# A change to a kernel

A Trainium2 kernel in raw Bass. Each change is traced through the code before it is run; then its result is given, and at the end why.

## The inputs

From the reference program:

~~~python
D_MODEL = 1024
BATCH = 1
SEQ = 128
DEPTH = 4
DEC_BATCH = 1
DEC_SEQ = 256
PAST_LEN = 128
GRID_W = 64
N_MIXERS = 3
N_GMLP_LAYERS = (DEPTH + 2) // 3
N_SSD_LAYERS = (DEPTH + 1) // 3
N_HGRN_LAYERS = DEPTH // 3
ALPHA = (2.0 * DEPTH) ** 0.25
BETA = (8.0 * DEPTH) ** -0.25
LN_EPS = 1e-5
GMLP_CHUNK = 128
GMLP_WIDTH = 2 * D_MODEL
GMLP_GROUPS = 8
GMLP_GROUP_DIM = GMLP_WIDTH // GMLP_GROUPS
SSD_INNER = 2 * D_MODEL
SSD_HEADDIM = 64
SSD_HEADS = SSD_INNER // SSD_HEADDIM
SSD_GROUPS = 4
SSD_STATE = 128
SSD_CONV = 3
SSD_CHUNK = 128
SSD_CONV_DIM = SSD_INNER + 2 * SSD_GROUPS * SSD_STATE
SSD_IN_DIM = SSD_INNER + SSD_CONV_DIM + 2 * SSD_HEADS
HGRN_HEADS = 8
HGRN_KDIM = 128
HGRN_VDIM = D_MODEL // HGRN_HEADS
HGRN_KW = HGRN_HEADS * HGRN_KDIM
HGRN_VW = HGRN_HEADS * HGRN_VDIM
HGRN_CHUNK = 64
HGRN_IN_DIM = 3 * HGRN_KW + 2 * HGRN_VW
N_EXPERTS = 16
N_EXPERT_GROUPS = 4
EXPERTS_PER_GROUP = N_EXPERTS // N_EXPERT_GROUPS
TOP_K = 2
D_EXPERT = 256
~~~

The reference program's inputs, by name, type and shape:

~~~text
x_prompt: float32 [1, 128, 1024]
x_sample: float32 [1, 256, 1024]
state_ssd: float32 [1, 1, 2, 32, 64, 128]
state_hgrn: float32 [1, 1, 2, 8, 128, 128]
c: float32 [1, 1024]
c_ctx: float32 [1024]
w_mod: float32 [4, 1024, 6144]
b_mod: float32 [4, 6144]
ln_g: float32 [4, 2, 1024]
ln_b: float32 [4, 2, 1024]
gmlp_w_in: float32 [2, 1024, 4096]
gmlp_ln_g: float32 [2, 2048]
gmlp_ln_b: float32 [2, 2048]
gmlp_w_s: float32 [2, 8, 128, 128]
gmlp_b_s: float32 [2, 8, 128]
gmlp_w_out: float32 [2, 2048, 1024]
ssd_w_in: float32 [1, 1024, 5184]
ssd_conv_w: float32 [1, 3, 3072]
ssd_conv_b: float32 [1, 3072]
ssd_dt_bias: float32 [1, 2, 32]
ssd_a_log: float32 [1, 2, 32]
ssd_d_skip: float32 [1, 32]
ssd_norm_g: float32 [1, 2048]
ssd_w_out: float32 [1, 2048, 1024]
hgrn_w_in: float32 [1, 1024, 5120]
hgrn_lb_logits: float32 [4, 2, 1024]
hgrn_norm_g: float32 [1, 128]
hgrn_w_out: float32 [1, 1024, 1024]
moe_w_router: float32 [1024, 16]
moe_b_router: float32 [16]
moe_w_gu: float32 [4, 16, 1024, 512]
moe_w_down: float32 [4, 16, 256, 1024]
~~~

## The kernel

This version passes the check below. Parts that the changes do not touch are left out, as marked.

~~~python
import math
from contextlib import ExitStack
import concourse.bass as bass
import numpy as np
from concourse import mybir
F32 = mybir.dt.float32
F32R = mybir.dt.float32r
U32 = mybir.dt.uint32
I32 = mybir.dt.int32
BF16 = mybir.dt.bfloat16
ALU = mybir.AluOpType
ACT = mybir.ActivationFunctionType
AX = mybir.AxisListType
P = 128
D = 1024
KD = D // P
# ... lines 17 to 23 left out
GW = 2 * D
# ... lines 25 to 32 left out
SUB = 1024
RAW = 4
RING = 8
SPL = 4
# ... lines 37 to 43 stand in the diff
COLS = [("bmod", DEPTH * 48), ("lng", DEPTH * 16), ("lnb", DEPTH * 16), ("glng", 32), ("glnb", 32),
        ("convw", 72), ("convb", 24), ("dskip", 16), ("sng", 16), ("lbl", 64), ("hng", 1), ("cond", 16),
        ("dtb", 64), ("alog", 64), ("brout", 16), ("gkey", NG), ("ekey", NE)]
COL, _at = {}, 0
# ... lines 48 to 51 left out
def moe_mods(l):
    n = MODC - 2 * MOD_GROUP
    return {j * STEPS // n: j for j in range(n)} if l + 1 < DEPTH else {}
def moe_order(l):
    mods, order = moe_mods(l), []
    for s in range(STEPS):
        order += [("A", s), ("B", s)] + ([("M", mods[s])] if s in mods else []) + ([("D", s - 1)] if s else [])
    return order + [("D", STEPS - 1)]
def stream_plan():
    places, rows, wide = {}, [], []
    def part(name, n, k=KD, w=False):
        for _ in range(n):
# ... lines 64 to 70 stand in the diff
        if kind == "gmlp":
            for c in range(8):
                part(("mod", 0), 0 if l else V_MODS[c], 0)
                part((l, "v"), 1)
            part((l, "u"), 8)
        elif kind == "ssd":
            part((l, "dt"), 1); part((l, "xs"), 12); part((l, "z"), 8)
        else:
            part((l, "q"), 4)
            for c in range(8):
                part(("mod", l), 1 if c < MOD_GROUP else 0, 0)
                part((l, "f"), 1)
            part((l, "i"), 4); part((l, "g"), 4)
            outs, k = 4, KD
        for c in range(outs):
            for owner, _ in out_mods(l, c, outs):
                part(("mod", owner), 1, 0)
            part((l, "out"), 1, k)
        for what, _ in moe_order(l):
            part(("mod", l + 1) if what == "M" else (l, what), 1, 0 if what == "M" else -1, True)
    return places, rows, ring_slots(wide)
def ring_slots(wide):
    slots, fills, before, held, count, narrow, i = [], [], [], {}, [0] * RING, 0, 0
# ... lines 94 to 106 left out
def out_mods(l, c, outs):
    todo = ([(l, MODC - MOD_GROUP + j) for j in range(MOD_GROUP)] if l % 3 < 2 else []) + \
           ([(l + 1, j) for j in range(MOD_GROUP)] if l + 1 < DEPTH else [])
# ... lines 110 to 117 left out
def trunk(nc, A, O):
    places, chunk_rows, (slot_of, fill_of, held_before) = stream_plan()
    NCHUNK = len(chunk_rows)
    NSUB = 2 * NCHUNK
    order_of = [s for s in range(NSUB) if chunk_rows[s // 2] > 0]
    nth = [0]
# ... lines 124 to 129 stand in the diff
    with ctx:
        def sem(name):
            return ctx.enter_context(nc.semaphore(name))
        place = [0]
        limit = 53200 * 4
# ... lines 135 to 144 left out
        ring = at("ring", [P, RING, 2 * SUB], F32, place[0])
# ... lines 146 to 155 left out
        ident = fixed("ident", [P, P])
# ... lines 157 to 159 left out
        cond = fixed("cond_s", [P, KD, 2])
# ... lines 161 to 163 left out
        def ar(name, shape, dt=F32, kb=0.0):
            return at(name, shape, dt, AR + int(kb * KB))
# ... lines 166 to 174 left out
        AR = place[0]
        sq = ar("ln_sq", [P, KD, T], F32, 0)
        h32 = ar("h32", [P, KD, T], F32, 12)
# ... lines 178 to 183 stand in the diff
        gws = ar("gws", [P, 8, P], F32, 72)
        gu = ar("gu", [P, 4, T], F32, 76)
        gat = ar("gat", [P, T], F32, 82)
# ... lines 187 to 194 left out
        thi = at("thi", [P, NT, D], F32R, hoff)
        tlo = at("tlo", [P, NT, D], F32R, hoff + 4 * KD * T)
        iota = ar("iota", [P, NW * P], F32, 36)
        ohi = ar("ohi", [P, NW, D], F32R, 0)
        olo = ar("olo", [P, NW, D], F32R, 24)
# ... lines 200 to 248 left out
        hv = ar("hv", [P, NT, D], F32, 60)
# ... lines 250 to 264 left out
        hon = ar("hon", [P, 2, T], F32, 80)
        hsq = ar("hsq", [P, 2, T], F32, 84)
        ps = ctx.enter_context(nc.psum_tensor("ps", [P, 8, 512], F32))
        def bank(b):
# ... lines 269 to 275 stand in the diff
            group_ready rank_done slot_ready spread_ready gid_ready cw_ready cws_done cws_ready dslot_ready srow_done srow_ready
            gather_done xg_ready moe_used sg_ready hid_ready hidt_done hidt_ready ohi_ready olo_ready back_ready moe_done
            dve_step act_step pool_step out_done ssd_in gstat_done gstd_done dt_act dt_vec acs_done
            stage_ready conv_ready xbc_ready xpose_done xpose_read cb_done cb_read s0_in
# ... lines 280 to 284 left out
        S = {n: sem(n) for n in names}
# ... lines 286 to 289 left out
        def _(sp):
            def load(c, src):
                p = held_before[c]
                if p is None:
                    if slot_of[c] >= RAW:
# ... lines 295 to 300 stand in the diff
                    sp.wait_ge(S["moe_used"], used[p])
                fill(c, src)
            def fill(c, src):
                dst = ring[:, slot_of[c], :].rearrange("p (k n) -> p k n", k=src.shape[1])
                sp.dma_start(dst, src).then_inc(raw_in[slot_of[c]], 16)
            def run(name, start, end, view, lo=0):
                for j in range(start, end):
                    load(places[name][j], view[lo + j])
            def load_mod(l, q):
                load(places["mod", l][q], mview[l][q // MOD_GROUP][q % MOD_GROUP])
            def run_out(l, view):
                outs = len(places[l, "out"])
                for c in range(outs):
                    for owner, q in out_mods(l, c, outs):
                        load_mod(owner, q)
                    load(places[l, "out"][c], view[c])
            v8 = lambda w: w.rearrange("(k p) (c n) -> c p k n", p=P, n=2 * P)
            v16 = lambda w: w.rearrange("(k p) (c n) -> c p k n", p=P, n=P)
# ... lines 319 to 325 stand in the diff
                    sp.dma_start(ident[:, :], A["masks"][:, 0:P]).then_inc(S["x_in"], 16)
                    sp.dma_start(le0[:, :], A["masks"][:, P:2 * P]).then_inc(S["const_in"], 16)
                    sp.dma_start(wrt[:, :, :], A["w_router"].rearrange("(k p) e -> p k e", p=P)).then_inc(S["router_in"], 16)
            for l in range(DEPTH):
                kind = ("gmlp", "ssd", "hgrn")[l % 3]
                if kind == "gmlp":
                    g = l // 3
                    win = v8(A["gmlp_w_in"][g])
                    if l:
                        for c in range(EARLY):
                            load(places[l, "v"][c], win[8 + c])
                        sp.wait_ge(S["hl_ready"], 8 * (l + 1))
                    sp.dma_start(gws[:, :, :], A["gmlp_ws"][g]).then_inc(S["gmlp_in"], 16)
                    sp.dma_start(gbs[:, :, :], A["gmlp_bs"][g:g + 1, :].partition_broadcast(P)).then_inc(S["gmlp_in"], 16)
                    for c in range(EARLY if l else 0, 8):
                        for j in range(0 if l else V_MODS[c]):
                            load_mod(0, START_MODS + sum(V_MODS[:c]) + j)
                        load(places[l, "v"][c], win[8 + c])
                    run((l, "u"), 0, 8, win)
                    run_out(l, v16(A["gmlp_w_out"][g]))
                elif kind == "ssd":
# ... lines 347 to 350 left out
                    sp.wait_ge(S["hl_ready"], 8 * (l + 1))
                    sp.dma_start(tri[:, :, :], A["masks"][:, P:3 * P]).then_inc(S["ssd_in"], 16)
                    sp.dma_start(lim[:, :, :], A["masks"][:, 3 * P:5 * P]).then_inc(S["ssd_in"], 16)
# ... lines 354 to 356 left out
                    for g in range(SG_):
                        if g:
                            sp.wait_ge(S["y_read"], 6 * g)
                        else:
                            sp.wait_ge(S["acs_done"], 2)
                        sp.dma_start(s0[:, :, :], A["s_ssd"][:, :, g * 512:(g + 1) * 512].rearrange("d n c -> n d c")).then_inc(S["s0_in"], 16)
# ... lines 363 to 365 left out
                else:
                    w = v8(A["hgrn_w_in"][0])
                    run((l, "q"), 0, EARLY, w)
                    sp.wait_ge(S["hl_ready"], 8 * (l + 1))
                    sp.dma_start(lvl[:, :, :], A["levels"]).then_inc(S["hgrn_in"], 16)
                    sp.dma_start(hs0[:, :, :, :], A["s_hgrn"]).then_inc(S["hgrn_in"], 16)
                    run((l, "q"), EARLY, 4, w)
                    for c in range(8):
                        if c < MOD_GROUP:
                            load_mod(l, MODC - MOD_GROUP + c)
                        load(places[l, "f"][c], w[4 + c])
# ... lines 377 to 382 left out
                for what, j in moe_order(l):
                    if what == "M":
                        load_mod(l + 1, MOD_GROUP + j)
                        continue
                    w, e = divmod(j, EG)
                    if w >= NG and not first:
                        sp.wait_ge(S["gid_ready"], l + 1)
                        for i in range(NW - NG):
                            first[NG + i] = sp.value_load(gidx[0:1, i:i + 1], min_val=0, max_val=NE - EG)
                    one = slice(w * EG + e, w * EG + e + 1) if w < NG else bass.ds(first[w] + e, 1)
                    load(places[l, what][j], dn[one][0] if what == "D" else gu_[one][0][int(what == "B")])
            sp.wait_ge(S["x_ready"], 8 * (2 * DEPTH + 1))
            sp.dma_start(O["y_t"], x[:, :, :]).then_inc(S["out_done"], 16)
            sp.wait_ge(S["out_done"], 16)
            sp.wait_ge(S["st_out"], 16 * 2 * SG_)
            for d in range(2):
                sp.wait_ge(hst_out[d], 16 * HH)
        def sb(name, j=0):
            part = places[name]
            return 2 * part[j // 2] + j % 2 if j < 2 * len(part) else 2 * part[-1] + 2 + j - 2 * len(part)
        def end_of_experts(l):
            return 2 * places[l, "D"][-1] + 2
# ... lines 405 to 412 left out
        def act_ssd(act, l, feed):
            for j in range(24):
# ... lines 415 to 428 left out
                act.wait_ge(S["sub_done"], nth[s] + 1)
# ... lines 430 to 432 left out
                act.activation(stg[:, j % 2, LC + 3:T + 3], ps[:, j % 4, LC:T], ACT.Copy).then_inc(S["stage_ready"], 1)
# ... lines 434 to 439 left out
            for n in range(15):
# ... lines 441 to 443 left out
                act.activation(dst, ps[:, 4 + n % 4, :], ACT.Copy).then_inc(S["xpose_read"], 1)
            for g in range(SG_):
                act.wait_ge(S["cb_done"], g + 1)
                act.activation(cb[:, :, :].rearrange("p t n -> p (t n)"), bank(6 + g % 2), ACT.Copy).then_inc(S["cb_read"], 1)
                for d in range(2):
                    act.wait_ge(S["st_done"], 4 * g + d + 1)
                    act.activation(sce[0][:, d, :, :].rearrange("p a b -> p (a b)"), ps[:, 4 + d, :], ACT.Copy).then_inc(S["stout_read"], 1)
# ... lines 451 to 453 left out
                for u in range(6 * g, 6 * g + 6):
# ... lines 455 to 468 left out
                    if z_pair(u) is not None:
                        act.wait_ge(S["sub_done"], nth[sb((l, "z"), z_pair(u) + 1)] + 1)
                        act.activation(ps[:, 4:6, 0:T], ps[:, 4:6, 0:T], ACT.Silu).then_inc(S["z_act"], 2)
            for j in range(17):
                if j % 2 == 0 and j < 8:
                    feed(sb((l, "z"), SCAN_Z + j // 2) + 3)
                if j % 2 == 0 and 2 <= j < 10:
                    f = SCAN_Z + j // 2 - 1
                    act.wait_ge(S["sub_done"], nth[sb((l, "z"), f)] + 1)
# ... lines 478 to 480 left out
                if j:
# ... lines 482 to 486 left out
                    act.activation(syh[:, j - 1, :], sgy[:, (j - 1) % 2, :], ACT.Copy).then_inc(S["syh_ready"], 1)
# ... lines 488 to 509 left out
        def pe_ssd(pe, l, claim, release, full, by_token, out_tiles):
            s = sb((l, "dt"))
            pe.wait_ge(S["lo_ready"], nth[s] + 2)
# ... lines 513 to 522 left out
            ins.then_inc(S["sub_done"], 2)
            for j in range(24):
                s = sb((l, "xs"), j)
                pe.wait_ge(S["lo_ready"], nth[s] + 1)
# ... lines 527 to 564 left out
            for g in range(SG_):
# ... lines 566 to 582 left out
                for u in range(6 * g, 6 * g + 6):
# ... lines 584 to 601 left out
                    if z_of(u) is not None:
                        f = z_of(u)
                        s = sb((l, "z"), f)
                        pe.wait_ge(S["lo_ready"], nth[s] + 1)
# ... lines 606 to 614 left out
            for j in range(16):
                if j % 2 == 0 and j < 8:
                    f = SCAN_Z + j // 2
                    s = sb((l, "z"), f)
                    pe.wait_ge(S["lo_ready"], nth[s] + 1)
# ... lines 620 to 626 left out
        def dve_ssd(dve, l, link, start_residual, residual, out_chunk_mods, mod_take):
            w3 = lambda n: dtw[:, n, :].rearrange("p (t h) -> p t h", t=NT)
            dve.wait_ge(S["sub_done"], nth[sb((l, "dt"))] + 2)
# ... lines 630 to 739 left out
            for m in range(KD):
                out_chunk_mods(l, m, 1)
                dve.wait_ge(S["sub_done"], nth[sb((l, "out"), 2 * m + 1)] + 1)
# ... lines 743 to 746 left out
        def act_hgrn(act, l, feed):
# ... lines 748 to 750 left out
            for j in range(8):
                s = sb((l, "q"), j)
                feed(s + 3)
                act.wait_ge(S["sub_done"], nth[s] + 1)
                act.activation(hq[:, j, :], bank(j % 4), ACT.Copy).then_inc(S["q_evac"], 1)
            for j in range(16):
                s = sb((l, "f"), j)
                feed(s + 3)
                act.wait_ge(S["sub_done"], nth[s] + 1)
                act.activation(hk[:, j // 8, j % 8, :], bank(j % 4), ACT.Sigmoid).then_inc(S["f_act"], 1)
            for c in range(4):
                s = sb((l, "i"), 2 * c)
                feed(s + 3)
                act.wait_ge(S["sub_done"], nth[s] + 2)
# ... lines 765 to 771 left out
            for h in range(HH):
# ... lines 773 to 780 left out
                if h:
                    act.wait_ge(S["o_done"], h)
                    act.activation(hq[:, h - 1, :], bank(2 + (h - 1) % 2), ACT.Copy).then_inc(S["o_read"], 1)
# ... lines 784 to 790 left out
                for j in range(2):
# ... lines 792 to 794 left out
                    act.activation(hsto[j][:, :], ps[:, 6 + j, 0:P], ACT.Copy).then_inc(S["stout_read"], 1)
                    act.wait_ge(S["stout_read"], 2 * SG_ + 2 * h + j + 1)
                    act.dma_start(O["n_hgrn"][:, j, h, :], hsto[j][:, :]).then_inc(hst_out[j], 16)
                for j in range(LEVELS):
                    n = LEVELS * h + j
                    act.wait_ge(S["u_sub"], n + 1)
                    act.wait_ge(S["w_sub"], n + 1)
                    act.activation(uw_at(h, j + 1)[:, :, :], uw_at(h, j + 1)[:, :, :], ACT.Exp).then_inc(S["u_exp"], 1)
            act.wait_ge(S["o_done"], HH)
            act.activation(hq[:, HH - 1, :], bank(2 + (HH - 1) % 2), ACT.Copy).then_inc(S["o_read"], 1)
# ... lines 805 to 821 left out
            for j in range(9):
                if j < 8:
                    s = sb((l, "g"), j)
                    feed(s + 3)
                    act.wait_ge(S["sub_done"], nth[s] + 1)
# ... lines 827 to 829 left out
                if j:
                    act.wait_ge(S["hon_ready"], j)
                    act.activation(hoh[:, j - 1, :], hon[:, (j - 1) % 2, :], ACT.Copy).then_inc(S["hoh_ready"], 1)
# ... lines 833 to 845 left out
        def pool_hgrn(pool, l, feed):
# ... lines 847 to 852 left out
            for h in range(HH):
# ... lines 854 to 856 left out
                for j in range(LEVELS + 1):
                    if j < LEVELS:
# ... lines 859 to 863 left out
                        pool.tensor_tensor(W[:, :, 0, :], G[:, :, 0, :], rg, ALU.subtract).then_inc(S["w_sub"], 1)
                    if j:
                        pool.wait_ge(S["u_exp"], LEVELS * h + j)
                        W = uw_at(h, j)[:, 1, :]
                        pool.tensor_tensor(W, W, hq[:, h, :], ALU.mult).then_inc(S["wq_ready"], 1)
# ... lines 869 to 872 left out
        def pe_hgrn(pe, l, claim, release, full, by_token, out_tiles, mod_sum):
            for part, n, name in (("q", 8, "q_evac"), ("f", 16, "f_act")):
                for j in range(n):
                    s = sb((l, part), j)
                    pe.wait_ge(S["lo_ready"], nth[s] + 1)
# ... lines 878 to 881 left out
            for c in range(4):
                s = sb((l, "i"), 2 * c)
                pe.wait_ge(S["lo_ready"], nth[s] + 2)
# ... lines 885 to 892 left out
            pe.wait_ge(S["mod_read"], 6 * l + 6)
            pe.wait_ge(S["hgrn_in"], 32)
            for h in range(HH):
# ... lines 896 to 904 left out
                for j in range(4):
# ... lines 906 to 909 left out
                    pe.transpose(ps[:, 4 + n % 2, 0:P], hkh[:, n % 2, :], ident[:, :]).then_inc(S["khT_done"], 1)
# ... lines 911 to 913 left out
                for j in range(LEVELS + 1):
                    n = (LEVELS + 1) * h + j
                    pe.wait_ge(S["uw_ready"], n + 1)
                    if j:
                        pe.wait_ge(S["wq_ready"], LEVELS * h + j)
# ... lines 919 to 940 left out
            def g_tile(j):
                s = sb((l, "g"), j)
                pe.wait_ge(S["lo_ready"], nth[s] + 1)
# ... lines 944 to 957 left out
        def dve_hgrn(dve, l, link, start_residual, residual, out_chunk_mods, mod_take, mod_chunk):
# ... lines 959 to 1062 left out
            for m in range(KD):
                out_chunk_mods(l, m, 2)
                dve.wait_ge(S["sub_done"], nth[sb((l, "out"), m)] + 1)
# ... lines 1066 to 1068 left out
        def split_waits(eng, n):
            c = order_of[n] // 2
            chunk_in(eng, c)
            if n >= SPL:
                eng.wait_ge(S["sub_done"], n - SPL + 1)
            for l in range(DEPTH - 1):
                if n == nth[end_of_experts(l)]:
                    eng.wait_ge(S["moe_used"], used[places[l, "D"][-1]])
                    eng.wait_ge(S["mac_step"], 4 * (mod_at.index(places["mod", l + 1][MODC - MOD_GROUP - 1]) + 1))
        def chunk_in(eng, c):
            eng.wait_ge(raw_in[slot_of[c]], 16 * fill_of[c])
# ... lines 1080 to 1093 left out
        def _(act):
            chain = Chain(act, S["act_step"])
            fed = [0]
            def high(n):
                s0 = order_of[n]
                split_waits(act, n)
                act.activation(split_sub(whi, s0), raw_sub(s0), ACT.Copy).then_inc(S["hi_ready"], 1)
            def feed(upto):
                first = min(upto - SPL + 1, NSUB)
                while fed[0] <= min(nth[first] + SPL - 1, nth[NSUB] - 1) and order_of[fed[0]] // 2 < first // 2 + RAW:
                    high(fed[0])
                    fed[0] += 1
            def layer_norm(q, last=False):
# ... lines 1107 to 1112 left out
                for k in range(KD):
# ... lines 1114 to 1116 left out
                    if w and not last:
                        act.wait_ge(S["h32_ready"], 8 * (q + 1) + k + 1)
                        act.activation(hh[:, k, :], h32[:, k, :], ACT.Copy).then_inc(S["hh_ready"], 1)
            def gmlp(l):
                u = l // 3
                for c in range(8):
                    s = sb((l, "v"), 2 * c)
                    feed(s + 3)
                    act.wait_ge(S["sub_done"], nth[s] + 2)
# ... lines 1126 to 1131 left out
                def product_high(j):
                    act.wait_ge(S["s32_ready"], 16 * u + j + 1)
                    act.activation(gsh[:, j, :], gs32[:, j % 2, :], ACT.Copy).then_inc(S["sh_ready"], 1)
                for j in range(16):
                    s = sb((l, "u"), j)
                    feed(s + 3)
                    act.wait_ge(S["sub_done"], nth[s] + 1)
# ... lines 1139 to 1148 left out
            def experts(l):
                n0 = STEPS * l
                def tokens_high(i):
                    act.wait_ge(S["tok_done"], 6 * l + i + 1)
                    act.activation(thi[:, i % NT, (i // NT) * 512:(i // NT) * 512 + 512], ps[:, i % 4, :], ACT.Copy).then_inc(S["thi_ready"], 1)
                def hidden_over(s):
                    act.wait_ge(S["hidt_done"], n0 + s + 1)
                    if s >= 2:
                        act.wait_ge(S["moe_used"], used[places[l, "D"][s - 2]])
                    act.activation(hidt[:, s % 2, :, :].rearrange("p a n -> p (a n)"), ps[:, 2, (s % 2) * DE:(s % 2 + 1) * DE],
                                   ACT.Copy).then_inc(S["hidt_ready"], 1)
                def window_high(w):
                    act.wait_ge(S["moe_used"], used[places[l, "D"][EG * w + EG - 1]])
                    for h in range(2):
                        act.activation(ohi[:, w, 512 * h:512 * h + 512], ps[:, OUT_BANKS[w % 2][h], :], ACT.Copy).then_inc(S["ohi_ready"], 1)
# ... lines 1164 to 1169 left out
                for k in range(KD):
                    act.wait_ge(S["gather_done"], 16 * l + 2 * k + 1)
                    act.activation(xg[:, 0:NG, k, :], ps[:, 2 * (k % 2), :].rearrange("p (w n) -> p w n", n=P), ACT.Copy).then_inc(S["xg_ready"], 1)
                    act.wait_ge(S["gather_done"], 16 * l + 2 * k + 2)
                    act.activation(xg[:, NG:NW, k, :], ps[:, 2 * (k % 2) + 1, 0:(NW - NG) * P].rearrange("p (w n) -> p w n", n=P),
                                   ACT.Copy).then_inc(S["xg_ready"], 1)
                for s in range(STEPS):
                    if s:
                        hidden_over(s - 1)
                    act.wait_ge(S["moe_used"], used[places[l, "B"][s]])
# ... lines 1180 to 1182 left out
                    if s and s % EG == 0:
                        window_high(s // EG - 1)
                hidden_over(STEPS - 1)
# ... lines 1186 to 1191 stand in the diff
            feed(sb((0, "v")) + 3)
            for l in range(DEPTH):
                if l % 3 == 0:
                    gmlp(l)
                elif l % 3 == 1:
# ... lines 1197 to 1205 left out
        def _(pool):
            chain = Chain(pool, S["pool_step"])
            fed = [0]
            def low(n):
                s0 = order_of[n]
                pool.wait_ge(S["hi_ready"], n + 1)
                pool.tensor_tensor(split_sub(wlo, s0), raw_sub(s0), split_sub(whi, s0).bitcast(F32),
                                   ALU.subtract).then_inc(S["lo_ready"], 1)
            def feed(upto):
                first = min(upto - SPL + 1, NSUB)
                while fed[0] <= min(nth[first] + SPL - 1, nth[NSUB] - 1) and order_of[fed[0]] // 2 < first // 2 + RAW:
                    low(fed[0])
                    fed[0] += 1
# ... lines 1219 to 1230 left out
            def experts(l):
                pool.wait_ge(S["sub_done"], nth[2 * places[l, "out"][-1] + 2])
# ... lines 1233 to 1235 left out
            pool.memset(mean_d[:, :], 1.0 / D)
            pool.memset(ones_b[:, :], 1.0)
            pool.iota(gbase[:, :], [[P, NG]], base=0, channel_multiplier=0, allow_small_or_imprecise_dtypes=True)
# ... lines 1239 to 1244 stand in the diff
            pool.wait_ge(S["const_in"], 16)
            pool.tensor_tensor(below[:, :], le0[:, :], ident[:, :], ALU.subtract).then_inc(S["below_set"], 1)
            for l in range(DEPTH):
                if l % 3 == 0:
                    gmlp(l)
                elif l % 3 == 1:
# ... lines 1251 to 1259 left out
        def _(pe):
            release = {}
            def claim(b, name, value):
                if b in release:
                    pe.wait_ge(*release[b])
                release[b] = (S[name], value)
# ... lines 1266 to 1269 left out
            def full(s0, out, rhi, rlo, k0=0, first=True, last=True, arrives=None):
# ... lines 1271 to 1276 left out
                ins.then_inc(S["sub_done"], 1)
            def by_token(s0, outs, arrives=None):
                pair = lambda w, k: w[:, nth[s0] % SPL:nth[s0] % SPL + 2, k * P:(k + 1) * P]
                outs = [o.rearrange("p (a n) -> p a n", a=2) for o in outs]
                for k in range(KD):
                    if arrives is not None:
                        pe.wait_ge(S["hl_ready"], 8 * arrives + k + 1)
                    for t in range(NT):
                        tk = slice(t * P, (t + 1) * P)
                        pe.matmul(outs[t], hh[:, k, tk], pair(whi, k), start=(k == 0), stop=False)
                        pe.matmul(outs[t], hl[:, k, tk], pair(whi, k), start=False, stop=False)
# ... lines 1288 to 1299 stand in the diff
                if k == 0:
                    claim(6, "diff_ready", 4 * q + 4)
                ins = pe.matmul(bank(6), mean_d[:, :], y[:, k, :], start=(k == 0), stop=(k == KD - 1))
                if k == KD - 1:
                    ins.then_inc(S["mean_done"], 1)
            def variance(q):
                claim(5, "std_ready", q + 1)
# ... lines 1307 to 1310 left out
            def out_tiles(l, rhi, rlo, halves, ready, count):
                q = 2 * l
                for m in range(KD):
                    claim(m % 4, "y_ready", 8 * q + m + 1)
                    for h in range(halves):
                        s = sb((l, "out"), halves * m + h)
                        pe.wait_ge(S["lo_ready"], nth[s] + 1)
                        full(s, bank(m % 4), rhi, rlo, 8 * h, h == 0, h == halves - 1, None if m else (ready, count + 8 * h))
                    for group in sums_after(l, m):
                        mod_sum(group)
# ... lines 1321 to 1323 left out
            def gmlp(l):
                u = l // 3
                for c in range(8):
                    s = sb((l, "v"), 2 * c)
                    pe.wait_ge(S["lo_ready"], nth[s] + 2)
# ... lines 1329 to 1336 stand in the diff
                    for t in range(NT):
                        ins = pe.matmul(ps[:, 4 + j % 2, t * P:(t + 1) * P], gv[:, t, j * P:(j + 1) * P], gws[:, j // 2, :],
                                        start=True, stop=True)
                    ins.then_inc(S["mix_done"], 1)
                for j in range(16):
                    s = sb((l, "u"), j)
                    pe.wait_ge(S["lo_ready"], nth[s] + 1)
                    claim(j % 4, "u_evac", 16 * u + j + 1)
                    full(s, bank(j % 4), hh, hl)
                    if j == 0:
                        pe.wait_ge(S["gmlp_in"], 32 * (u + 1))
                        for h in range(2):
                            claim(6 + h, "rows_read", 2 * u + h + 1)
                            if h:
                                pe.wait_ge(S["mod_read"], 6 * l + 5)
# ... lines 1352 to 1360 left out
            def experts(l):
                n0, q, mods = STEPS * l, 2 * l + 1, moe_mods(l)
                for t in range(NT):
                    claim(4 + t, "route_ready", l + 1)
                def to_tokens(half):
                    for t in range(NT):
                        i = NT * half + t
                        claim(i % 4, "tlo_ready", 2 * NT * l + i + 1)
                        for k in range(4):
                            ins = pe.transpose(ps[:, i % 4, k * P:(k + 1) * P], h32[:, 4 * half + k, toks(t)], ident[:, :])
# ... lines 1371 to 1384 left out
                claim(4, "slot_ready", l + 1)
# ... lines 1386 to 1393 left out
                for k in range(KD):
                    for part, (a, b) in enumerate(((0, NG * P), (NG * P, NW * P))):
                        at_bank = 2 * (k % 2) + part
                        claim(at_bank, "xg_ready", 16 * l + 2 * k + part + 1)
# ... lines 1398 to 1403 left out
                claim(5, "cws_ready", l + 1)
# ... lines 1405 to 1410 left out
                claim(6, "srow_ready", l + 1)
                pe.matmul(bank(6), ones[:, :], dslot[:, :, :].rearrange("p t n -> p (t n)"), start=True, stop=True).then_inc(S["srow_done"], 1)
                def whole(what, s, k):
                    c = places[l, what][s]
                    return ring[:, slot_of[c], :].rearrange("p (k n) -> p k n", k=k)
                def hidden_over(s):
                    pe.wait_ge(S["hid_ready"], n0 + s + 1)
                    if s == 0:
                        claim(2, "hidt_ready", n0 + STEPS)
                    elif s >= 2:
                        pe.wait_ge(S["hidt_ready"], n0 + s - 1)
                    for i in range(2):
                        ins = pe.transpose(ps[:, 2, (s % 2) * DE + i * P:(s % 2) * DE + (i + 1) * P], hid[:, s % 2, i * P:(i + 1) * P], ident[:, :])
                    ins.then_inc(S["hidt_done"], 1)
                def gate_up(s):
                    w, e = divmod(s, EG)
                    claim(s % 2, "hid_ready", n0 + s + 1)
                    for k in range(KD):
                        what = "AB"[k // 4]
                        if k % 4 == 0:
                            chunk_in(pe, places[l, what][s])
# ... lines 1432 to 1436 left out
                def down(s):
                    w, e = divmod(s, EG)
                    chunk_in(pe, places[l, "D"][s])
                    pe.wait_ge(S["hidt_ready"], n0 + s + 1)
                    if e == 0:
                        for h in range(2):
                            claim(OUT_BANKS[w % 2][h], "olo_ready", 2 * (NW * l + w) + h + 1)
                    for k in range(2):
                        for h in range(2):
                            ins = pe.matmul(ps[:, OUT_BANKS[w % 2][h], :], hidt[:, s % 2, k, :], whole("D", s, 2)[:, k, 512 * h:512 * h + 512],
# ... lines 1447 to 1450 left out
                for s in range(STEPS):
                    gate_up(s)
                    if s:
                        down(s - 1)
                        if s - 1 in mods and mods[s - 1] % MOD_GROUP == MOD_GROUP - 1:
                            mod_sum(6 * (l + 1) + 1 + mods[s - 1] // MOD_GROUP)
# ... lines 1457 to 1459 left out
                for m in range(KD):
                    claim(m % 3, "y_ready", 8 * q + m + 1)
# ... lines 1462 to 1465 left out
                        ins = pe.matmul(bank(m % 3), olo[:, w, m * P:(m + 1) * P], back[:, w, :], start=False, stop=(w == NW - 1))
                    ins.then_inc(S["moe_done"], 1)
                    if m:
# ... lines 1469 to 1476 stand in the diff
                elif l % 3 == 1:
                    pe_ssd(pe, l, claim, release, full, by_token, out_tiles)
                else:
                    pe_hgrn(pe, l, claim, release, full, by_token, out_tiles, mod_sum)
                variance(2 * l)
                experts(l)
                variance(2 * l + 1)
        @block.vector
        def _(dve):
# ... lines 1486 to 1492 stand in the diff
                    dve.wait_ge(S["cond_ready"], 1)
                elif q == 0:
                    dve.wait_ge(S["mod_summed"], m // MOD_GROUP)
                for k in range(2):
                    for v in range(2):
                        by = cond[:, 2 * q + k, v:v + 1]
# ... lines 1499 to 1505 stand in the diff
            def mod_take(group):
                l, g = divmod(group, 6)
                dve.wait_ge(S["mod_summed"], group + 1)
                dve.tensor_tensor(mods[:, l % 2, 8 * g:8 * g + 8, :], ps[:, 7, 0:16].rearrange("p (j c) -> p j c", c=2),
                                  c_("bmod", 48 * l + 8 * g, 8).unsqueeze(2).to_broadcast([P, 8, 2]), ALU.add).then_inc(S["mod_read"], 1)
# ... lines 1511 to 1514 left out
            def prepare_scale(l, which):
                par, sc, sh = (l % 2, 32, 24) if which == 0 else ((l + 1) % 2, 8, 0)
                dve.wait_ge(S["mod_read"], 6 * l + 5 + (6 if which else 0))
# ... lines 1518 to 1543 left out
            def start_residual(q):
                dve.wait_ge(S["x_ready"], 8 * (q + 1))
                dve.wait_ge(S["mod_read"], 6 * (q // 2) + 5)
# ... lines 1547 to 1552 left out
            def gmlp(l):
                u = l // 3
                if l == 0:
                    for m in range(START_MODS, START_MODS + sum(V_MODS)):
                        mod_chunk(m)
                        if m % MOD_GROUP == MOD_GROUP - 1:
                            mod_take(m // MOD_GROUP)
# ... lines 1560 to 1592 left out
                for m in range(KD):
                    out_chunk_mods(l, m, 1)
                    dve.wait_ge(S["sub_done"], nth[sb((l, "out"), 2 * m + 1)] + 1)
# ... lines 1596 to 1598 left out
            def route(l):
# ... lines 1600 to 1641 left out
                dve.tensor_tensor(dslot[:, :, :], ident[:, :].unsqueeze(1).to_broadcast([P, NT, P]),
# ... lines 1643 to 1667 left out
            def experts(l):
                n0, mods = STEPS * l, moe_mods(l)
                last_of = lambda s: s in mods and mods[s] % MOD_GROUP == MOD_GROUP - 1
# ... lines 1671 to 1684 left out
                for s in range(STEPS):
# ... lines 1686 to 1693 left out
                    if last_of(s - 2):
                        mod_take(6 * (l + 1) + 1 + mods[s - 2] // MOD_GROUP)
                    if s in mods:
                        mod_chunk(MODC * (l + 1) + MOD_GROUP + mods[s])
                    if 3 * EG + 2 <= s < 3 * EG + 2 + NW:
                        i = s - 3 * EG - 2
                        if i == 0:
                            dve.wait_ge(S["srow_ready"], l + 1)
                            dve.wait_ge(S["moe_used"], used[places[l, "B"][3 * EG - 1]])
                        dve.tensor_scalar(back[:, i, :], srow[:, :], pcol[:, i:i + 1], None, ALU.is_equal).then_inc(S["back_ready"], 1)
                for s in range(STEPS, STEPS + 2):
                    if last_of(s - 2):
                        mod_take(6 * (l + 1) + 1 + mods[s - 2] // MOD_GROUP)
                window_low(NW - 1)
                dve.wait_ge(S["moe_used"], used[places[l, "D"][STEPS - 1]])
                start_residual(2 * l + 1)
# ... lines 1710 to 1722 stand in the diff
            for k in range(KD):
                modulate(x, k)
            for l in range(DEPTH):
                if l % 3 == 0:
                    gmlp(l)
                elif l % 3 == 1:
                    dve_ssd(dve, l, link, start_residual, residual, out_chunk_mods, mod_take)
                else:
                    dve_hgrn(dve, l, link, start_residual, residual, out_chunk_mods, mod_take, mod_chunk)
# ... lines 1732 to 1747 left out
def positions():
    grid_w, quarter = 64, D // 4
# ... lines 1750 to 1753 left out
    ar, ac = r[:, None] * freq[None, :], col[:, None] * freq[None, :]
    pos = np.concatenate([np.sin(ar), np.cos(ar), np.sin(ac), np.cos(ac)], -1).astype(np.float32)
    return np.ascontiguousarray(pos.T.reshape(KD, P, LS).transpose(1, 0, 2))
def kernel(**inputs):
# ... lines 1758 to 1764 left out
    cond = np.stack([f["c_ctx"].reshape(KD, P), f["c"].reshape(KD, P)], 1)
    columns = [tiles(f["b_mod"]), tiles(f["ln_g"]), tiles(f["ln_b"]), tiles(f["gmlp_ln_g"]), tiles(f["gmlp_ln_b"]),
               tiles(f["ssd_conv_w"]), tiles(f["ssd_conv_b"]), tiles(np.repeat(f["ssd_d_skip"], SP_, 1)),
               tiles(f["ssd_norm_g"]), tiles(f["hgrn_lb_logits"]), tiles(f["hgrn_norm_g"]), tiles(cond),
# ... lines 1769 to 1791 left out
    out = np.asarray(r["o_y_t"]).transpose(1, 0, 2).reshape(D, T).T
# ... lines 1793 to 1796 left out
~~~

## The check

Each version is built for the chip and then run in the instruction-level simulator with its race detector on. The run must end, and the outputs must be finite and agree with the reference within bounds. A version can fail by a data race, a semaphore race, a deadlock, NaN or inf, wrong values, a read of memory that it has not written, or a refusal by the build. The simulator fills memory that was never written with NaN and refuses most reads of bytes that still belong to an earlier tile. The race detector takes semaphore waits and drains, with what follows from them, as order. Queue order serves between TensorE's matmuls and transposes, except in the row-tile case below; on another engine it does not order a compute instruction's write after an earlier compute instruction's read, whatever the distance. It also counts as data races, when nothing orders them, two engines on one PSUM bank and 32-partition quadrant, reads included; two matmuls from different row tiles of one tiling mode into one bank and quadrant; and two Pool instructions in which different Q7 cores both read or both write the same 16 partitions, the cores being counted from each operand's start partition. A wait on an engine's compute instruction covers its earlier compute instructions. Most reads of SBUF or PSUM bytes last written under another tensor's name are refused, padding included.

## Change 1, to the kernel above

~~~diff
--- before.py
+++ after.py
@@ -37,7 +37,8 @@
 MODC = 6 * D // 256
 MOD_GROUP = MODC // 6
 START_MODS = 2 * MOD_GROUP
-V_MODS = (2,) * 6 + (0,) * 2
+V_MODS = (0,) + (2,) * 6 + (0,)
+PE_GROUPS = (1,)
 EARLY = 3
 NW = 6
 STEPS = NW * EG
@@ -64,7 +65,10 @@
             places.setdefault(name, []).append(len(rows))
             rows.append(k)
             wide.append(w)
-    part(("mod", 0), START_MODS, 0)
+    for _ in range(MOD_GROUP):
+        part(("mod", 0), 1, 0)
+        part("mod by PE", 1, -2)
+    places["mod", 0] += places["mod by PE"]
     for l in range(DEPTH):
         kind = ("gmlp", "ssd", "hgrn")[l % 3]
         outs, k = 8, 16
@@ -124,6 +128,8 @@
     for s in range(NSUB):
         nth.append(nth[-1] + (chunk_rows[s // 2] > 0))
     mod_at = [c for c in range(NCHUNK) if chunk_rows[c] == 0]
+    pe_mod_at = [c for c in range(NCHUNK) if chunk_rows[c] == -2]
+    group_of_mac = lambda group: group - sum(1 for g in PE_GROUPS if g < group)
     whole_at = [c for c in range(NCHUNK) if chunk_rows[c] < 0]
     used = {c: n + 1 for n, c in enumerate(whole_at)}
     ctx = ExitStack()
@@ -178,6 +184,7 @@
         std = ar("ln_std", [P, T], F32, 84)
         rstd = ar("ln_rstd", [P, T], F32, 86)
         macc = ar("macc", [P, 2, D], F32, 76)
+        mrow = ar("mrow", [P, D], F32, 84)
         gv = ar("gv", [P, NT, GW], F32, 0)
         gsh = ar("gsh", [P, 16, T], F32R, 24)
         gsl = ar("gsl", [P, 16, T], F32R, 48)
@@ -269,7 +276,7 @@
             return ps[:, b, 0:T]
         raw_in = [sem(f"raw_in{i}") for i in range(RING)]
         hst_out = [sem(f"hst_out{d}") for d in range(2)]
-        names = """cols_in x_in consts_set hi_ready lo_ready sub_done w_sub wq_ready mac_step mod_summed mod_read cond_ready
+        names = """cols_in x_in consts_set hi_ready lo_ready sub_done w_sub wq_ready mac_step pe_mod_used mod_row mod_summed mod_read cond_ready
             h32_ready hh_ready hl_ready y_ready mean_done diff_ready sq_ready var_done std_ready norm_ready x_ready
             v_evac v_norm u_evac rows_done rows_read mix_done a_ready s32_ready sh_ready sl_ready gmlp_in
             router_in router_done route_ready const_in below_set iota_ready tok_done thi_ready tlo_ready
@@ -295,6 +302,8 @@
                         sp.wait_ge(S["sub_done"], nth[2 * c])
                 elif chunk_rows[p] > 0:
                     sp.wait_ge(S["sub_done"], nth[2 * p] + 2)
+                elif chunk_rows[p] == -2:
+                    sp.wait_ge(S["pe_mod_used"], pe_mod_at.index(p) + 1)
                 elif chunk_rows[p] == 0:
                     sp.wait_ge(S["mac_step"], 4 * (mod_at.index(p) + 1))
                 else:
@@ -319,7 +328,7 @@
             sp.dma_start(cols[:, :], A["cols"]).then_inc(S["cols_in"], 16)
             mview = [A["w_mod"][l].rearrange("(q k p) (g n) -> g q p k n", p=P, k=2, n=D) for l in range(DEPTH)]
             for j in range(START_MODS):
-                load_mod(0, j)
+                load_mod(0, j // 2 + MOD_GROUP * (j % 2))
                 if j == 3:
                     sp.dma_start(x[:, :, :], A["x_t"]).then_inc(S["x_in"], 16)
                     sp.dma_start(h32[:, :, 0:LS], A["pos_t"]).then_inc(S["x_in"], 16)
@@ -1186,6 +1195,11 @@
                 window_high(NW - 1)
             act.wait_ge(S["cols_in"], 16)
             act.activation(cond[:, :, :].rearrange("p k c -> p (k c)"), c_("cond", 0, 16), ACT.Silu).then_inc(S["cond_ready"], 1)
+            act.wait_ge(S["pe_mod_used"], MOD_GROUP)
+            for h in range(2):
+                ins = act.activation(mrow[0:2, 512 * h:512 * h + 512], ps[32 * h:32 * h + 2, 6, :], ACT.Copy)
+            ins.then_inc(S["mod_row"], 1)
+            feed(sb((0, "v")) + 1)
             for k in range(KD):
                 act.wait_ge(S["h32_ready"], k + 1)
                 act.activation(hh[:, k, :], h32[:, k, :], ACT.Copy).then_inc(S["hh_ready"], 1)
@@ -1239,6 +1253,7 @@
             pool.iota(gover[:, :], [[-P, NG]], base=(NG - 1) * P, channel_multiplier=0, allow_small_or_imprecise_dtypes=True)
             pool.iota(pcol[:, :], [[P, NW]], base=0, channel_multiplier=1, allow_small_or_imprecise_dtypes=True)
             pool.memset(eps[:, :], EPS).then_inc(S["consts_set"], 1)
+            feed(sb((0, "v")) + 1)
             hidden_low(0)
             feed(sb((0, "v")) + 3)
             pool.wait_ge(S["x_in"], 48)
@@ -1288,12 +1303,28 @@
                         ins = pe.matmul(outs[t], hh[:, k, tk], pair(wlo, k), start=False, stop=(k == KD - 1))
                 ins.then_inc(S["sub_done"], 2)
             def mod_sum(group):
-                pe.wait_ge(S["mac_step"], 16 * (group + 1))
+                pe.wait_ge(S["mac_step"], 16 * (group_of_mac(group) + 1))
                 claim(7, "mod_read", group + 1)
                 for j in range(KD):
                     for v in range(2):
                         ins = pe.matmul(ps[:, 7, 2 * j + v:2 * j + v + 1], macc[:, v, j * P:(j + 1) * P], ones[:, 0:1],
                                         start=True, stop=True)
+                ins.then_inc(S["mod_summed"], 1)
+            def mod_product(l, q, b):
+                c = places["mod", l][q]
+                chunk_in(pe, c)
+                w = ring[:, slot_of[c], :].rearrange("p (k n) -> p k n", k=2)
+                for k in range(2):
+                    at_k = 2 * (q % MOD_GROUP) + k
+                    for h in range(2):
+                        ins = pe.matmul(ps[32 * h:32 * h + 2, b, :], cond[:, at_k, :], w[:, k, 512 * h:512 * h + 512],
+                                        start=(at_k == 0), stop=(at_k == KD - 1))
+                ins.then_inc(S["pe_mod_used"], 1)
+            def mod_turn(group):
+                pe.wait_ge(S["mod_row"], PE_GROUPS.index(group) + 1)
+                claim(7, "mod_read", group + 1)
+                for j in range(KD):
+                    ins = pe.transpose(ps[:, 7, 2 * j:2 * j + 2], mrow[0:2, j * P:(j + 1) * P], ident[0:2, 0:2])
                 ins.then_inc(S["mod_summed"], 1)
             def mean_step(q, k):
                 pe.wait_ge(S["y_ready"], 8 * q + k + 1)
@@ -1329,8 +1360,8 @@
                     for t in range(NT):
                         claim(3 * (c % 2) + t, "v_evac", 8 * u + c + 1)
                     by_token(s, [ps[:, 3 * (c % 2) + t, 0:256] for t in range(NT)], None if c else l)
-                    if l == 0 and c in (1, 3, 5):
-                        mod_sum(2 + c // 2)
+                    if l == 0 and c in (2, 4, 6):
+                        mod_sum(1 + c // 2)
                 def mix(j):
                     pe.wait_ge(S["v_norm"], 3 * u + 3)
                     claim(4 + j % 2, "a_ready", 16 * u + j + 1)
@@ -1469,8 +1500,13 @@
                         mean_step(q, m - 1)
                 mean_step(q, KD - 1)
             pe.wait_ge(S["consts_set"], 1)
+            pe.wait_ge(S["cond_ready"], 1)
+            claim(6, "mod_row", 1)
+            for j in range(MOD_GROUP):
+                mod_product(0, MOD_GROUP + j, 6)
+            pe.wait_ge(S["x_in"], 48)
             mod_sum(0)
-            mod_sum(1)
+            mod_turn(1)
             for l in range(DEPTH):
                 if l % 3 == 0:
                     gmlp(l)
@@ -1486,7 +1522,8 @@
             chain = Chain(dve, S["dve_step"])
             link = chain.link
             def mod_chunk(m):
-                c, q = mod_at[m], m % MOD_GROUP
+                q, steps = m % MOD_GROUP, 4 * (MOD_GROUP * group_of_mac(m // MOD_GROUP) + m % MOD_GROUP)
+                c = mod_at[steps // 4]
                 chunk_in(dve, c)
                 w = ring[:, slot_of[c], :].rearrange("p (k n) -> p k n", k=2)
                 if m == 0:
@@ -1499,7 +1536,7 @@
                         if q == 0 and k == 0:
                             ins = dve.tensor_scalar(macc[:, v, :], w[:, k, :], by, None, ALU.mult)
                         else:
-                            dve.wait_ge(S["mac_step"], 4 * m + 2 * k + v - 1)
+                            dve.wait_ge(S["mac_step"], steps + 2 * k + v - 1)
                             ins = dve.scalar_tensor_tensor(out=macc[:, v, :], in0=w[:, k, :], scalar=by, in1=macc[:, v, :],
                                                            op0=ALU.mult, op1=ALU.add)
                         ins.then_inc(S["mac_step"], 1)
@@ -1710,13 +1747,13 @@
                 for m in range(KD):
                     dve.wait_ge(S["moe_done"], 8 * l + m + 1)
                     residual(l, m, bank(m % 3), 40)
-            for m in range(START_MODS):
+            for m in range(MOD_GROUP):
                 mod_chunk(m)
-                if m % MOD_GROUP == MOD_GROUP - 1:
-                    mod_take(m // MOD_GROUP)
-            dve.wait_ge(S["mod_read"], 2)
             dve.wait_ge(S["x_in"], 48)
             dve.tensor_tensor(x[:, :, LC:T], x[:, :, LC:T], h32[:, :, 0:LS], ALU.add).then_inc(S["x_ready"], 8)
+            mod_take(0)
+            mod_take(1)
+            dve.wait_ge(S["mod_read"], 2)
             dve.wait_ge(S["x_ready"], 8)
             link(dve.tensor_scalar(cmod[:, 0, :, :], mods[:, 0, 8:16, :], 1.0, None, ALU.add))
             link(dve.tensor_copy(cmod[:, 1, :, :], mods[:, 0, 0:8, :]))
~~~

### Trace

1. The hunks in order.
- Constants: V_MODS moves from (2,)*6+(0,)*2 to (0,)+(2,)*6+(0,), and PE_GROUPS=(1,) is new.
- stream_plan: the first eight mod chunks alternate between rows 0 and rows -2.
- trunk: adds pe_mod_at and group_of_mac, next to the unchanged whole_at and used.
- mrow is a new [P, D] F32 buffer at arena offset 84.
- Semaphores pe_mod_used and mod_row are new.
- SP `load`: a branch for -2, and a new load order in the start loop.
- ACT: waits for pe_mod_used, copies bank 6 to mrow, feeds two splits early.
- Pool: an early feed.
- PE: mod_sum threshold, mod_product (bank 6), mod_turn (bank 7), mod_sum placement in gmlp, start sequence.
- DVE: mod_chunk indices, start loop and take order.

2. Stream order. MODC=24, MOD_GROUP=4, START_MODS=8. The loop appends chunks 0,2,4,6 under ("mod",0) with rows 0, and 1,3,5,7 under "mod by PE" with rows -2. After the `+=`, places["mod",0] starts [0,2,4,6,1,3,5,7]. Does SP load in that order? `load_mod(0, j // 2 + MOD_GROUP * (j % 2))` gives q=0,4,1,5,2,6,3,7, hence chunks 0,1,2,...,7. The later mods start at index 8 = START_MODS in both plan and load, with V_MODS used by both. Orders agree.

3. Reuse of ring slots. If the narrow chunks rotate over RAW=4 slots, chunk 4 follows chunk 0 and waits mac_step>=4; chunk 5 follows chunk 1, and takes the new branch, pe_mod_used >= 0+1. mod_product increments once per chunk in q order 4..7, which is chunks 1,3,5,7, matching pe_mod_at. The slot assignment itself (lines 94 to 106) is left out.

4. Counters of the mac path. group_of_mac(0)=0, group_of_mac(2)=1, group_of_mac(3)=2. For m=0: steps=0, c=mod_at[0]=0. For m=3: steps=12, c=mod_at[3]=6. For m=8: steps=4*(4*1+0)=16, c=mod_at[4], the first V_MODS chunk. The link wait `steps + 2 * k + v - 1` follows the same count. mod_sum(2) waits 16*2=32, met after eight mac chunks. mod_summed still rises once per group, through mod_sum or mod_turn, so `dve.wait_ge(S["mod_summed"], m // MOD_GROUP)` at m=8 wants 2 and gets 2. In gmlp, c=2,4,6 give groups 2,3,4, after loads at c=1-2, 3-4, 5-6. Consistent.

5. The PE product. lhsT is cond[:, at_k, :], 128x2; rhs is w[:, k, 512h:512h+512], 128x512; output is ps[32h:32h+2, 6, :], one full bank of 512 fp32, in quadrants 0 and 1. Does start at at_k=0 for h=1 clear the bits of h=0? The PSUM page of the Trainium skill says the clear covers the bank on the quadrants written, so the two groups are independent. q=4,k=0 gives at_k=0; q=7,k=1 gives at_k=7=KD-1. Accumulation is whole. cond is written by ACT under cond_ready, for which PE waits.

6. The row copy and turn. ACT waits `pe_mod_used` 4 and then reads bank 6; PE's next claim of bank 6 waits mod_row 1, since claim recorded it. The second ACT copy's increment covers the first by the check's rule. mod_turn waits mod_row 1, then mod_read>=1 for bank 7. DVE performs mod_take(0) after the x add, which needs only x_in 48, so no cycle there. ident arrives under x_in (x, pos and ident, 48), for which PE waits before mod_turn. Output ps[:,7,2j:2j+2] is 128x2, the same layout mod_take reads. Closed.

7. mrow covers 84 to 88, above macc (76 to 84), and shares bytes with std and rstd. T=384 makes std 1.5 KiB. Could std be written before the turn reads mrow? The first variance comes after mod_turn on PE, and std follows var_done. The read precedes. Whether the arena has 0.5 KiB beyond rstd's end is in left-out lines; the growth is small.

8. Early feeds. v chunk 0 is chunk 8, sub-chunk 16. feed(17): first=14, nth[14]=0, so the bound is 3, and `order_of[fed] // 2 < 7 + 4` admits chunk 8 only (chunk 11 is next). Two splits run on ACT; they need chunk 8 loaded, which waits only on DVE or PE uses of start mods. Pool follows on hi_ready, after consts_set has been issued. No cycle.

9. The -2 mark against other uses of chunk_rows. order_of takes >0 and mod_at takes ==0, so neither sees -2. But the unchanged line `whole_at = [c for c in range(NCHUNK) if chunk_rows[c] < 0]` does take them. Before, only expert chunks (`0 if what == "M" else -1`) were negative. Now whole_at begins 1,3,5,7, and `used = {c: n + 1 ...}` gives these 1 to 4. Does anything raise moe_used for them? mod_product ends in `ins.then_inc(S["pe_mod_used"], 1)` only. So every expert value is four too high.

10. Following this in layer 0's experts. Order A0 B0 A1 B1 D0, with M's not counted: used is 5,6,7,8,9, where it was 1,2,3,4,5. The exact moe_used increments are in left-out lines, but the passing numbering fixes one per expert chunk. PE runs gate_up(0) and at most gate_up(1), reaching moe_used 4, then down(0) stops at `pe.wait_ge(S["hidt_ready"], n0 + s + 1)`, value 1. hidt_ready comes from ACT's hidden_over(0), called at s=1, after ACT at s=0 has passed `act.wait_ge(S["moe_used"], used[places[l, "B"][s]])`, now 6. moe_used cannot reach 6 without down(0). ACT waits for PE and PE for ACT.

11. A second way to the same end: EG=4, NW=6, STEPS=24, so the expert chunks number 3*24*4=288, while DVE's last wait on used of the final D asks 292. No schedule meets it. SP's slot waits on used[p] are late by the same four.

12. Weighing. The start-up path with mod_product, mrow and mod_turn holds up on semaphores, banks and layout. The certain fault is the four -2 chunks counted in `used` with no moe_used increment, met in the first layer's experts on every schedule, before any output is written. The forecast is a deadlock, with ACT stuck on moe_used 6 and PE on hidt_ready 1. A build refusal for space at mrow is only a remote alternative.

Verdict before the run: it deadlocks (chance of passing: 3 in 100).

### Result

The version deadlocked.

~~~text
DeadlockException: Deadlock detected!
simulate(): machine quiescent with 22 timeline(s) still parked — deadlock:
  core 0 I-17700: parked on SemWait { wait: SyncWait { sync_type: semaphore, id: 169, ant_name: Some("sg_ready"), wait_mode: sem_ge_imm, wait_value: Some(1), wait_reg: None }, receive_overhead_ns: 7 }
  core 0 I-2122: parked on SemWait { wait: SyncWait { sync_type: semaphore, id: 168, ant_name: Some("moe_used"), wait_mode: sem_ge_imm, wait_value: Some(6), wait_reg: None }, receive_overhead_ns: 8 }
  core 0 I-296: parked on SemWait { wait: SyncWait { sync_type: semaphore, id: 168, ant_name: Some("moe_used"), wait_mode: sem_ge_imm, wait_value: Some(5), wait_reg: None }, receive_overhead_ns: 0 }
  core 0 I-4838: parked on SemWait { wait: SyncWait { sync_type: semaphore, id: 113, ant_name: Some("hi_ready"), wait_mode: sem_ge_imm, wait_value: Some(49), wait_reg: None }, receive_overhead_ns: 35 }
[cut]
~~~

## Trying a fix

Steps 9 to 11 found it. The message's parked `moe_used` waits, 6 and 5, match the shifted B0 and A0 values; the message is cut. The unchanged `whole_at` test `< 0` must select only the expert mark -1, which restores `used` for every waiter at once.

~~~diff
--- before.py
+++ after.py
@@ -131,5 +131,5 @@
     pe_mod_at = [c for c in range(NCHUNK) if chunk_rows[c] == -2]
     group_of_mac = lambda group: group - sum(1 for g in PE_GROUPS if g < group)
-    whole_at = [c for c in range(NCHUNK) if chunk_rows[c] < 0]
+    whole_at = [c for c in range(NCHUNK) if chunk_rows[c] == -1]
     used = {c: n + 1 for n, c in enumerate(whole_at)}
     ctx = ExitStack()
~~~

Expert chunks are numbered 1 to 288 again, so B0 waits for `moe_used` 2 and the last D for 288, as in the passing kernel. The -2 chunks keep their own `pe_mod_used` branch in `load`. The remaining risk is a fault that the deadlock hid: a race over `mrow`, a wrong value in the turned group, or a left-out line that counts `mac_step` the old way. The printed counts agree, so a pass is likely. Chance of passing: 88 in 100.

The patched version passed the check.

The pass confirms that the numbering was the fault and that no second one was hidden from this check; the patched version was not run on a chip. The patch cures the fault, adds no order and gives up nothing. "must select only" is too strong: `used` could drop the -2 chunks itself. "1 to 288" takes `EG` as 4, inferred from `EXPERTS_PER_GROUP`, since its own line is left out.

## Why change 1 failed

The rule comes from the code: a `moe_used` threshold taken from `used` must count only chunks whose use increments `moe_used`. Before the change `chunk_rows[c] < 0` was safe, because only expert chunks were negative.

A chip would likely hang too (not run): the Trainium skill's page on debugging hangs names unsatisfiable semaphore waits as a cause.

The trace in hindsight. The forecast was right. Step 9 decided it, by reading the unchanged `whole_at` line against the new mark -2; step 10's value of 6 for ACT is the printed one.

Step 10 is very likely false in "down(0) stops at" `hidt_ready` 1, and step 12 repeats "PE on hidt_ready 1". That semaphore follows `hidt_done`, from PE's own `hidden_over(0)`, which first waits for `hid_ready` 1. The call stands in left-out lines, but it must come before the wait in `down(0)`, or the kernel above could not pass. `hid_ready` likely needs `sg_ready`, for which the message shows a wait for 1 still parked, so PE likely halts there or earlier; the message excerpt does not show where.

Steps 3, 7 and 10 lean on left-out lines, for slots, arena end and `moe_used` increments; step 11's EG=4 is inferred. The patched version's pass shows for this check that the slots, the arena end and the increments hold up; it does not show the value of EG.

To carry over. When a change adds a new marker value to a table, check every unchanged comparison over that table, and count each derived wait threshold against the instructions that increment its semaphore.
